# A change to a kernel

A Trainium2 kernel in Tile for eight cores. Each change is traced through the code before it is run; then its result is given, and at the end why.

## The inputs

From the reference program:

~~~python
D_MODEL = 2048
BATCH = 1
SEQ = 256
DEPTH = 1
MIX_WIDTH = D_MODEL
GDN_WIDTH = MIX_WIDTH // 2
POOL_WIDTH = MIX_WIDTH - GDN_WIDTH
GDN_HEAD_DIM = 128
GDN_HEADS = GDN_WIDTH // GDN_HEAD_DIM
CONV_K = 4
CHUNK = 64
POOL_WINDOWS = (2, 4, 8, 16)
POOL_GROUPS = len(POOL_WINDOWS)
POOL_GROUP_DIM = POOL_WIDTH // POOL_GROUPS
MEM_LEN = 256
XATTN_HEADS = 4
XATTN_HEAD_DIM = D_MODEL // XATTN_HEADS
D_FF = 4 * D_MODEL
IN_COLS = 4 * GDN_WIDTH + 2 * GDN_HEADS + POOL_WIDTH
DEEPNORM_ALPHA = (2.0 * DEPTH) ** 0.25
DEEPNORM_BETA = (8.0 * DEPTH) ** -0.25
LN_EPS = 1e-5
NORM_EPS = 1e-6
kernel_name = "hybrid_gdn_pool_deepnorm_layer"
~~~

The reference program's inputs, by name, type and shape, before any split over the cores:

~~~text
x: bfloat16 [1, 256, 2048]
mem: bfloat16 [1, 256, 2048]
w_in: bfloat16 [1, 2048, 5136]
conv_w: bfloat16 [1, 4, 3072]
a_log: bfloat16 [1, 8]
dt_bias: bfloat16 [1, 8]
gdn_norm_w: bfloat16 [1, 128]
pool_w: bfloat16 [1, 4, 256, 256]
pool_scale: bfloat16 [1, 1024]
w_out: bfloat16 [1, 2048, 2048]
ln1_g: bfloat16 [1, 2048]
ln1_b: bfloat16 [1, 2048]
xq_w: bfloat16 [1, 2048, 2048]
xk_w: bfloat16 [1, 2048, 2048]
xv_w: bfloat16 [1, 2048, 2048]
xo_w: bfloat16 [1, 2048, 2048]
ln2_g: bfloat16 [1, 2048]
ln2_b: bfloat16 [1, 2048]
w_up: bfloat16 [1, 2048, 8192]
w_down: bfloat16 [1, 8192, 2048]
ln3_g: bfloat16 [1, 2048]
ln3_b: bfloat16 [1, 2048]
~~~

## The kernel

This version passes the check below. Parts that the changes do not touch are left out, as marked.

~~~python
import math
import numpy as np
import ml_dtypes
import concourse.bass as bass
from concourse import mybir
BF = mybir.dt.bfloat16
F32 = mybir.dt.float32
ACT = mybir.ActivationFunctionType
ALU = mybir.AluOpType
AX = mybir.AxisListType
ALPHA = 2.0 ** 0.25
LN_EPS = 1e-5
# ... lines 13 to 32 left out
def _pack(parts, dt):
    offs, cols, o = {}, [], 0
# ... lines 35 to 40 left out
def _tables():
# ... lines 42 to 64 left out
    sc = np.zeros((128, 2))
    sc[0:16:2, 0] = 1.0 / 2048
    sc[1:16:2, 1] = 1.0 / 2048
    fp["selc"] = sc
    tf, foffs = _pack(fp, np.float32)
    core = np.zeros((8, 128, 10), np.float32)
    band = np.zeros((8, 256, 256), np.float32)
    t = np.arange(256)
    for k in range(8):
        core[k, :, k] = 1.0
        core[k, :, 8 + k % 2] = 1.0
        win = 2 << (k // 2)
        m = (t[:, None] <= t[None, :]) & (t[:, None] > t[None, :] - win)
        band[k] = m / np.minimum(t[None, :] + 1, win) - np.eye(256)
    return tb, offs, tf, foffs, core, band.astype(ml_dtypes.bfloat16), np.eye(128).astype(ml_dtypes.bfloat16)
def kernel(tc, ins, outs):
# ... lines 81 to 84 left out
    tf_d = nc.inline_tensor(tf, name="tbl_f")
    core_d = nc.inline_tensor(core_np, name="tbl_core")
    band_d = nc.inline_tensor(band_np, name="tbl_band")
    pid = nc.sync.partition_id()
    pair = nc.s_assert_within(pid >> 1, 0, 3)
    V, S, G, T = nc.vector, nc.scalar, nc.gpsimd, nc.tensor
    dma, gdma = nc.sync.dma_start, nc.gpsimd.dma_start
    ET = mybir.EngineType
    def copyS(out, in_, scale=1.0):
        return S.activation(out, in_, ACT.Identity, scale=scale)
    def copyV(out, in_):
        return V.tensor_copy(out, in_)
    def mm(out, lhsT, rhs, start=True, stop=True):
# ... lines 98 to 108 stand in the diff
                q[0] -= 1
            n -= 1
    def drain():
        while units or posts:
            fill(1)
    def job(fns, post, lag=4):
# ... lines 115 to 121 stand in the diff
            tc.manual_schedule(engines={ET.PE, ET.Activation, ET.DVE, ET.Pool, ET.SP}):
        def bankF(nm):
            return psF.tile([128, 512], F32, name=nm, tag="F")
        def bankC(nm):
            return psC.tile([128, 512], F32, name=nm, tag="C")
        def bankT(nm):
            return psT.tile([128, 1024], BF, name=nm, tag="T")
        identt = per.tile([128, 128], BF, name="identt")
        tbl = per.tile([128, tb.shape[1]], BF, name="tbl")
        tfl = per.tile([128, tf.shape[1]], F32, name="tfl")
        cor = per.tile([128, 10], F32, name="cor")
        ident = identt[:]
        def cb(k, p=128):
            o, n = offs[k]
            return tbl[0:p, o:o + n]
        def cf(k, p=128):
            o, n = foffs[k]
            return tfl[0:p, o:o + n]
        def bc(ap, n):
            return ap.unsqueeze(1).to_broadcast([128, n, 128])
        epc = per.tile([128, 4], F32, name="epc")
        S.preload_act_table_set("natural_log_exp_and_others")
        for n, e in enumerate((NORM_EPS, NORM_EPS, LN_EPS, 1.0)):
            V.memset(epc[:, n:n + 1], e)
        E_L2, E_RMS, E_LN, E_ONE = range(4)
        def powr(out, in_, eps, p):
            S.activation(out, in_, ACT.Ln, bias=epc[:, eps:eps + 1])
            S.activation(out, out, ACT.Exp, scale=p)
        wout = per.tile([128, 16, 256], BF, name="wout", tag="w3")
        xo = per.tile([128, 16, 256], BF, name="xo", tag="w2")
        wq = [per.tile([128, 16, 256], BF, name=f"wq{a}", tag=f"w{a}") for a in range(2)]
        Ka = per.tile([128, 8, 2, 256], BF, name="Ka")
        Va = per.tile([128, 8, 2, 256], BF, name="Va")
        U = per.tile([128, 8, 256], BF, name="U")
        Mg = per.tile([128, 8, 256], BF, name="Mg")
        Mp = per.tile([128, 8, 256], BF, name="Mp")
        H1 = per.tile([128, 16, 130], BF, name="H1")
        S1 = per.tile([16, 256], F32, name="S1")
        S2 = per.tile([16, 256], F32, name="S2")
        PT = per.tile([128, 8, 2, 128], BF, name="PT")
        H2 = per.tile([128, 16, 258], BF, name="H2")
        res = per.tile([128, 512], BF, name="res")
        rcv = [per.tile([128, 512], BF, name=f"rcv{j}") for j in range(8)]
        FG = [per.tile([128, 8, 256], BF, name=f"FG{j}") for j in range(2)]
        cols = per.tile([128, 128], F32, name="cols")
        xown = per.tile([128, 2, 256], BF, name="xown")
        Kh = per.tile([128, 4, 256], BF, name="Kh")
        lnr = per.tile([8, 4, 256], BF, name="lnr")
        shared = [Ka, Va, Mg, Mp, H1, S1, S2, PT, H2, res] + rcv + FG
        cctx = tc.collective(replica_groups=GROUPS, shared_outs=[t[:] for t in shared], sems=len(shared))
        with cctx as cc:
            sem_of = {id(t): cc.sems[n] for n, t in enumerate(shared)}
            def bcast(dst, src, tile_, **pat):
                s = sem_of[id(tile_)]
                inc = cc.remote_dma_broadcast_einops(dst, src, remote_sem=s, **pat)
                cc.wait_inc(s, inc, acquire=[dst])
            early = tc.sbuf_pool(name="early", bufs=1)
            ep = early.__enter__()
            wkt = {n: ep.tile([128, 16, 128], BF, name="w_" + n) for n in "kvqz"}
            wp = ep.tile([128, 16, 256], BF, name="wp")
# ... lines 182 to 188 stand in the diff
            pw = ep.tile([128, 2, 128], BF, name="pw")
            win = ins["w_in"][0]
            def wcols(start, n):
# ... lines 192 to 223 stand in the diff
                for j in range(8):
# ... lines 225 to 255 stand in the diff
            bas = ep.tile([128, 4], F32, name="bas")
            V.reduce_sum(bas[:], ba[:], AX.X)
            sc1f = ep.tile([128, 2], F32, name="sc1f")
            copyS(sc1f[:], sc1[:])
            bav = bas[:].rearrange("p (h c) -> p c h", c=2)
            sp = ep.tile([128, 2], F32, name="sp")
            spu = ep.tile([128, 6], F32, name="spu")
            V.tensor_scalar(spu[:, 0:2], bav[:, 1, :], sc1f[:, 1:2], None, ALU.add)
            V.tensor_scalar(spu[:, 2:4], spu[:, 0:2], -1.0, None, ALU.mult)
            V.tensor_tensor(spu[:, 2:4], spu[:, 0:2], spu[:, 2:4], ALU.min)
            ea = ep.tile([128, 1], F32, name="ea")
# ... lines 267 to 272 stand in the diff
            V.tensor_scalar(beta[:], beta[:], 1.0, None, ALU.add)
            V.reciprocal(beta[:], beta[:])
            V.tensor_scalar(nbeta[:], beta[:], -1.0, None, ALU.mult)
            V.scalar_tensor_tensor(sp[:], spu[:, 0:2], 0.0, spu[:, 4:6], ALU.max, ALU.add)
            graw = ep.tile([128, 2], F32, name="graw")
            V.tensor_scalar(graw[:], sp[:], ea[:], -1.0, ALU.mult, ALU.mult)
# ... lines 279 to 285 stand in the diff
                V.tensor_scalar(dB[:, h, :], ident, nbeta[:, h:h + 1], None, ALU.mult)
            eg = ep.tile([128, 4], F32, name="eg")
            S.activation(eg[:, 0:2], graw[:], ACT.Exp)
            V.tensor_tensor(eg[:, 2:4], eg[:, 0:2], nbeta[:], ALU.mult)
            MC = ep.tile([128, 2, 128], BF, name="MC")
            gB = ep.tile([128, 2, 128], BF, name="gB")
# ... lines 292 to 351 stand in the diff
            mm(p2[:, 0:128], gB[:, 1, :], cb("tri"), False, True)
            for e, (m, c) in enumerate((("low", 0), ("tri", 1))):
                mm(p2[:, 128 + e:129 + e], cb(m), ghl[:, c:c + 1], True, False)
                mm(p2[:, 128 + e:129 + e], cb(m), ghl[:, 2 + c:3 + c], False, True)
            MB = ep.tile([128, 2, 128], BF, name="MB")
            bes = ep.tile([128, 1], F32, name="bes")
# ... lines 358 to 394 stand in the diff
                state["ssq"] = norm("q", bankF)
            vb = ep.tile([128, 2, 128], BF, name="vb")
            def vtr():
                t = bankT("tr")
                for h in range(2):
                    T.transpose(t[:, h * 128:(h + 1) * 128], yy["v"][:, h * 128:(h + 1) * 128], ident)
                state["vt"] = t
            def vbs():
                for h in range(2):
                    V.tensor_scalar(vb[:, h, :], state["vt"][:, h * 128:(h + 1) * 128], beta[:, h:h + 1], None, ALU.mult)
            kdec = ep.tile([128, 128], BF, name="kdec")
            kbe = ep.tile([128, 128], BF, name="kbe")
            def ktr():
                t = bankT("tr")
                for h in range(2):
                    T.transpose(t[:, h * 128:(h + 1) * 128], kn[:, h * 128:(h + 1) * 128], ident)
                state["kt"] = t
            def kds():
                V.tensor_scalar(kdec[:], state["kt"][:, 0:128], ex2[:, 128:129], None, ALU.mult)
                V.tensor_scalar(kbe[:], state["kt"][:, 128:256], bes[:], None, ALU.mult)
            aT = ep.tile([128, 2, 128], BF, name="aT")
            qe = ep.tile([128, 128], BF, name="qe")
            def aqm():
                aq = bankF("aqp")
                for h in range(2):
                    hs = slice(h * 128, (h + 1) * 128)
                    mm(aq[:, hs], kn[:, hs], state["qn"][:, hs])
                state["aq"] = aq
            def aqs():
                V.scalar_tensor_tensor(aT[:], state["aq"][:, 0:256].rearrange("p (a b) -> p a b", a=2), sc, MB[:], ALU.mult, ALU.mult)
# ... lines 425 to 432 stand in the diff
            def ppm(h, kt):
                if kt == 0:
                    state["pp", h] = bankF("pp")
                mm(state["pp", h][:, 0:256], xT[:, kt, h * 128:(h + 1) * 128], wp[:, kt, :], kt == 0, kt == 15)
            def bandm(ct, h):
                if ct == 0 and h == 0:
                    state["pq"] = bankF("pq")
                mm(state["pq"][:, ct * 256:(ct + 1) * 256], pt_[:, h, ct * 128:(ct + 1) * 128], band[:, h, :], h == 0, h == 1)
            def pwm(ct):
                if ct == 0:
                    state["pm"] = bankF("pm")
                mm(state["pm"][:, 0:256], pw[:, ct, :], pld[:, ct, :], ct == 0, ct == 1)
            def pmpost():
                S.activation(mx[:], state["pm"][:, 0:256], ACT.Identity, scale=col(13))
                bcast(Mp[:], mx[:], Mp, repeat="R p f -> S p R f")
            def mtr(b, h, j):
                if j == 0:
                    state["mt"] = bankT("tr")
                for e in range(2):
                    kt = b * 8 + j + e
                    T.transpose(state["mt"][:, (j + e) * 128:(j + e + 1) * 128], mb[:, h, kt * 128:(kt + 1) * 128], ident)
            def mtpost(b, h):
                t = state["mt"]
                return lambda: evac(1, memT[:, b * 8:(b + 1) * 8, h * 128:(h + 1) * 128], t[:].rearrange("p (j c) -> p j c", j=8))
            kvs = ep.tile([128, 2, 2, 256], BF, name="kvs")
# ... lines 458 to 480 stand in the diff
                    evac(1, memT[:, b * 8:(b + 1) * 8, h * 128:(h + 1) * 128], state["mtb"].pop(0)[:].rearrange("p (j c) -> p j c", j=8))
                last = us[-1]
                def l2():
# ... lines 484 to 498 stand in the diff
            FILL = 5
            for s in lv:
                nxt = ep.tile([128, 2, 2, 128], BF, name="XX", tag="XX", bufs=2)
                ypt = ep.tile([128, 2, 128], BF, name="Yt", tag="Yt", bufs=2)
                for h in range(2):
                    yp = bankC("yp")
                    mm(yp[:, 0:128], ident, ident, True, False)
                    mm(yp[:, 0:128], AT[s][:, h, :], cur[h][:, 0, :], False, True)
                    cp(h, ypt[:, h, :], yp[:, 0:128])
                fill(FILL)
                for h in range(2):
                    xp = bankC("xp")
# ... lines 511 to 517 left out
                fill(FILL)
                cur = [nxt[:, 0], nxt[:, 1]]
            while "qn" not in state or "aq" not in state:
                fill(1)
            fill(5)
            uw = bankC("uw")
# ... lines 524 to 527 left out
            copyV(u1[:], uw[:, 0:128])
            copyS(nw2[:], uw[:, 128:256], scale=-1.0)
            fill(5)
            s1p = bankC("s1p")
            mm(s1p[:, 0:128], kdec[:], u1[:])
            s1 = ep.tile([128, 128], BF, name="s1")
            copyV(s1[:], s1p[:, 0:128])
            vnp = bankC("vnp")
            op = bankC("op")
            mm(vnp[:, 0:128], cur[1][:, 1, :], vb[:, 1, :], True, False)
            fill(5)
            mm(vnp[:, 0:128], nw2[:], s1[:], False, True)
            vn = ep.tile([128, 128], BF, name="vn")
            copyV(vn[:], vnp[:, 0:128])
            mm(op[:, 0:128], u1[:], aT[:, 0, :])
            mm(op[:, 128:256], s1[:], qe[:], True, False)
            fill(5)
            mm(op[:, 128:256], vn[:], aT[:, 1, :], False, True)
            osq = ep.tile([128, 256], BF, name="osq")
            S.activation(osq[:], op[:, 0:256], ACT.Square)
            ozz = ep.tile([128, 256], BF, name="ozz")
            V.tensor_tensor(ozz[:], op[:, 0:256], zz[:], ALU.mult)
            fill(5)
            msp = bankC("msp")
            mm(msp[:, 0:256], cb("mean128"), osq[:])
            rms = ep.tile([128, 256], F32, name="rms", tag="rs")
            powr(rms[:], msp[:, 0:256], E_RMS, -0.5)
            og = ep.tile([128, 256], BF, name="og")
# ... lines 556 to 582 stand in the diff
                for r in range(8):
                    mm(ph[i][:, 0:256], wout[:, r, i * 128:(i + 1) * 128], Mg[:, r, :], False, r == 7)
                V.scalar_tensor_tensor(h1p[:, i, :], xown[:, i, :], ALPHA, ph[i][:, 0:256], ALU.mult, ALU.add)
                S.activation(sq1[:, i, :], h1p[:, i, :], ACT.Square)
                V.tensor_scalar(src1[:, 0:2, i, 0:128], h1p[:, i, :].rearrange("p (t c) -> p t c", t=2), col(16 + i), None, ALU.mult)
            s1v = src1[:, :, :, 0:128]
            copyV(s1v[:, 2:4], s1v[:, 0:2])
            G.tensor_copy(s1v[:, 4:6], s1v[:, 0:2])
# ... lines 591 to 611 stand in the diff
            V.scalar_tensor_tensor(s1o[:], S1[:, 128:256], cor[0:16, 9:10], s1o[:], ALU.mult, ALU.add)
            pcs = bankC("pcs")
            mm(pcs[:, 0:128], cf("selm", 16), s1o[:])
            mm(pcs[:, 128:256], cf("selv", 16), s1o[:])
            mm(pcs[:, 256:258], s1o[:], cf("selc", 16))
            nmo = lp.tile([128, 128], F32, name="nmo")
            sdo = lp.tile([128, 128], F32, name="sdo")
            mv = lp.tile([128, 8], F32, name="mv")
# ... lines 620 to 622 left out
            powr(sdo[:], sdo[:], E_LN, 0.5)
            copyV(mv[:, 0:2], pcs[:, 256:258])
            V.tensor_tensor(mv[:, 2:3], mv[:, 0:1], mv[:, 0:1], ALU.mult)
            V.tensor_tensor(mv[:, 3:4], mv[:, 1:2], mv[:, 2:3], ALU.subtract)
            powr(mv[:, 5:6], mv[:, 3:4], E_LN, -0.5)
            V.tensor_scalar(mv[:, 5:6], mv[:, 5:6], 512.0 ** -0.5, None, ALU.mult)
            qT = lp.tile([128, 4, 128], BF, name="qT")
            for hc in range(4):
                pq_ = (bankF if hc % 2 else bankC)("pq")
                for kt in range(16):
                    mm(pq_[:, 0:130], wq[hc // 2][:, kt, (hc % 2) * 128:(hc % 2 + 1) * 128], H1[:, kt, :], kt == 0, kt == 15)
                gq = lp.tile([128, 2], F32, name="gq", tag="gq", bufs=2)
                qa = lp.tile([128, 128], F32, name="qa", tag="qa", bufs=2)
                copyS(gq[:], pq_[:, 128:130])
                V.scalar_tensor_tensor(qa[:], sdo[:], gq[:, 1:2], pq_[:, 0:128], ALU.mult, ALU.add)
                V.scalar_tensor_tensor(qT[:, hc, :], nmo[:], gq[:, 0:1], qa[:], ALU.mult, ALU.add)
            pS = bankC("pS")
            for hc in range(4):
                mm(pS[:, 0:256], qT[:, hc, :], Kh[:, hc, :], hc == 0, hc == 3)
            smx = lp.tile([128, 4], F32, name="smx")
            V.reduce_max(smx[:, 0:1], pS[:, 0:256], AX.X)
            V.tensor_scalar(smx[:, 1:2], smx[:, 0:1], mv[:, 5:6], -1.0, ALU.mult, ALU.mult)
            Pe = lp.tile([128, 256], F32, name="Pe")
            S.activation(Pe[:], pS[:, 0:256], ACT.Exp, bias=smx[:, 1:2], scale=mv[:, 5:6], accum_out=smx[:, 2:3])
            V.reciprocal(smx[:, 3:4], smx[:, 2:3])
            Pn = lp.tile([128, 256], BF, name="Pn")
            V.tensor_scalar(Pn[:], Pe[:], smx[:, 3:4], None, ALU.mult)
            t = bankT("tr")
            for m in range(2):
                T.transpose(t[:, m * 128:(m + 1) * 128], Pn[:, m * 128:(m + 1) * 128], ident)
# ... lines 653 to 658 stand in the diff
                    for ht in range(4):
                        mm(pu[:, mt * 256:(mt + 1) * 256], Va[:, 2 * hm + ht // 2, ht % 2, mt * 128:(mt + 1) * 128],
                           xo[:, 4 * hm + ht, :], ht == 0, ht == 3)
                evac(hm, U[:, 2 * hm:2 * hm + 2, :].rearrange("p a b -> p (a b)"), pu[:])
            def bstats(stt, nm):
                pb = bankC("pb")
                mm(pb[:, 0:256], cf("selm", 16), stt[:])
                mm(pb[:, 256:512], cf("selv", 16), stt[:])
                m = lp.tile([128, 256], F32, name=nm + "m")
                v = lp.tile([128, 256], F32, name=nm + "v")
                copyV(m[:], pb[:, 0:256])
                V.tensor_tensor(v[:], m[:], m[:], ALU.mult)
                V.scalar_tensor_tensor(v[:], v[:], -1.0, pb[:, 256:512], ALU.mult, ALU.add)
                return m, v
            m1, v1 = bstats(S1, "b1")
            r1 = lp.tile([128, 256], F32, name="r1")
            powr(r1[:], v1[:], E_LN, -0.5)
            ah1 = lp.tile([128, 2, 256], F32, name="ah1")
            agb = lp.tile([128, 4], F32, name="agb")
            V.tensor_scalar(agb[:], cols[:, 16:20], ALPHA, None, ALU.mult)
            for i in range(2):
                E = V if i == 0 else G
                E.tensor_tensor(ah1[:, i, :], h1p[:, i, :], m1[:], ALU.subtract)
                E.tensor_tensor(ah1[:, i, :], ah1[:, i, :], r1[:], ALU.mult)
                E.tensor_scalar(ah1[:, i, :], ah1[:, i, :], agb[:, i:i + 1], agb[:, 2 + i:3 + i], ALU.mult, ALU.add)
            for n in range(4):
                pl = bankF("pl")
                mm(pl[:, 0:256], cb("spread", 8), lnr[:, n, :])
                evac(n, lnb[:, n, :], pl[:, 0:256])
            h2p = lp.tile([128, 2, 256], BF, name="h2p")
            sq2 = lp.tile([128, 2, 256], BF, name="sq2")
            src2 = lp.tile([128, 2, 258], BF, name="src2")
            copyV(src2[:, :, 256:258], cols[:, 20:24].rearrange("p (g i) -> p i g", g=2))
            for i in range(2):
                px = bankC("px")
                n = 0
                for hm in range(4):
                    for mt in range(2):
                        mm(px[:, 0:256], U[:, 2 * hm + mt, i * 128:(i + 1) * 128], PT[:, 2 * hm:2 * hm + 2, mt, :], n == 0, n == 7)
                        n += 1
                V.tensor_tensor(h2p[:, i, :], px[:, 0:256], ah1[:, i, :], ALU.add)
                V.tensor_scalar(src2[:, i, 0:256], h2p[:, i, :], col(20 + i), None, ALU.mult)
                S.activation(sq2[:, i, :], h2p[:, i, :], ACT.Square)
            bcast(H2[:].rearrange("p (r i) c -> p r (i c)", r=8), src2[:].rearrange("p i c -> p (i c)"), H2, repeat="R p f -> S p R f")
            stats(h2p, sq2, S2, "st2")
            t = bankT("tr")
            for th in range(2):
                for i in range(2):
                    T.transpose(t[:, th * 256 + i * 128:th * 256 + (i + 1) * 128], h2p[:, i, th * 128:(th + 1) * 128], ident)
            srcr = lp.tile([128, 512], BF, name="srcr")
            copyS(srcr[:], t[:, 0:512])
            bcast(res[:], srcr[:], res, rearrange="R (S p) f -> S (R p) f")
            m2, v2 = bstats(S2, "b2")
            nm2 = lp.tile([128, 256], F32, name="nm2")
# ... lines 713 to 718 stand in the diff
                pu = (bankF if f % 2 else bankC)("pup")
                for kt in range(16):
                    mm(pu[:, 0:258], wup[f // 2][:, kt, (f % 2) * 128:(f % 2 + 1) * 128], H2[:, kt, :], kt == 0, kt == 15)
                gw = lp.tile([128, 2], F32, name="gw", tag="gw", bufs=3)
                copyS(gw[:], pu[:, 256:258])
                ta = lp.tile([128, 256], F32, name="ta", tag="ta", bufs=3)
                V.scalar_tensor_tensor(ta[:], sd2[:], gw[:, 1:2], pu[:, 0:256], ALU.mult, ALU.add)
                V.scalar_tensor_tensor(ta[:], nm2[:], gw[:, 0:1], ta[:], ALU.mult, ALU.add)
                V.scalar_tensor_tensor(ff[:, f, :], ta[:], 0.0, ta[:], ALU.max, ALU.mult)
            resf = lp.tile([128, 2, 2], F32, name="resf")
            jk = lp.tile([128, 256], F32, name="jk", tag="jk", bufs=2)
            for th in range(2):
                rv = res[:, th * 256:(th + 1) * 256]
                V.reduce_sum(resf[:, th, 0:1], rv, AX.X)
                S.activation(jk[:], rv, ACT.Square, accum_out=resf[:, th, 1:2])
            pr = bankC("pr")
            mm(pr[:, 0:4], cf("rowm"), resf[:].rearrange("p a b -> p (a b)"))
            rm = lp.tile([128, 2, 2], F32, name="rm")
            copyV(rm[:].rearrange("p a b -> p (a b)"), pr[:, 0:4])
            rr = lp.tile([128, 2, 4], F32, name="rr")
            r2 = []
            for th in range(2):
                V.tensor_tensor(rr[:, th, 0:1], rm[:, th, 0:1], rm[:, th, 0:1], ALU.mult)
                V.tensor_tensor(rr[:, th, 1:2], rm[:, th, 1:2], rr[:, th, 0:1], ALU.subtract)
                powr(rr[:, th, 2:3], rr[:, th, 1:2], E_LN, -0.5)
                powr(rr[:, th, 3:4], rr[:, th, 1:2], E_LN, -1.0)
                r = lp.tile([128, 256], F32, name=f"r2_{th}")
                V.tensor_scalar(r[:], res[:, th * 256:(th + 1) * 256], rm[:, th, 0:1], rr[:, th, 2:3], ALU.subtract, ALU.mult)
                G.tensor_tensor(r[:], r[:], lnb[:, 0, :], ALU.mult)
                G.tensor_tensor(r[:], r[:], lnb[:, 1, :], ALU.add)
# ... lines 749 to 759 left out
            for th in range(2):
# ... lines 761 to 779 left out
                fin = lp.tile([128, 256], BF, name=f"fin{th}")
# ... lines 781 to 786 left out
~~~

## The check

Each version is built for the chip and then run in the instruction-level simulator with its race detector on. The run must end, and the outputs must be finite and agree with the reference within bounds. A version can fail by a data race, a semaphore race, a deadlock, NaN or inf, wrong values, a read of memory that it has not written, or a refusal by the build. The simulator fills memory that was never written with NaN and refuses most reads of bytes that still belong to an earlier tile. Tile gives a tile its slot at its first write; tiles of one tag take their slots in the order in which the code first writes them, while other ready work may be reordered; a deadlock over slots is found when the kernel is built.

## Change 1, to the kernel above

~~~diff
--- before.py
+++ after.py
@@ -98,11 +98,15 @@
         return T.matmul(out, lhsT, rhs, start=start, stop=stop)
     def evac(n, out, in_):
         (copyS if n % 2 else copyV)(out, in_)
+    def gate(ap):
+        G.memset(ap, 0.0)
     units, posts = [], []
     def fill(n):
         while n > 0 and (units or posts):
-            if posts and (posts[0][0] <= 0 or not units):
-                posts.pop(0)[1]()
+            due = [q for q in posts if q[0] <= 0 or not units]
+            if due:
+                posts.remove(due[0])
+                due[0][1]()
                 continue
             units.pop(0)()
             for q in posts:
@@ -115,7 +119,8 @@
         last = fns[-1]
         def tail():
             last()
-            posts.append([lag, post])
+            for n, p in enumerate(post if isinstance(post, list) else [post]):
+                posts.append([lag + 3 * n, p])
         units.extend(fns[:-1] + [tail])
     with tc.sbuf_pool(name="per", bufs=1) as per, tc.psum_pool(name="psF", bufs=2) as psF, \
             tc.psum_pool(name="psT", bufs=2) as psT, tc.psum_pool(name="psC", bufs=4) as psC, \
@@ -182,7 +187,8 @@
             xT = ep.tile([128, 16, 256], BF, name="xT")
             xb = ep.tile([128, 2, 2048], BF, name="xb", tag="s0")
             memT = ep.tile([128, 16, 256], BF, name="memT")
-            xk = ep.tile([128, 16, 256], BF, name="xk", tag="xkv")
+            xk = ep.tile([128, 16, 256], BF, name="xk")
+            xv = ep.tile([128, 16, 256], BF, name="xv")
             wba = ep.tile([128, 16, 16], BF, name="wba")
             rows = ep.tile([128, 128], BF, name="rows")
             band = ep.tile([128, 2, 256], BF, name="band")
@@ -192,32 +198,26 @@
                 return win[:, bass.ds(start, n)].rearrange("(j p) c -> p j c", p=128)
             def wload(t, nm):
                 dma(out=t, in_=ins[nm][0].rearrange("(j p) c -> p j c", p=128))
+            sc1 = per.tile([128, 2], BF, name="sc1")
+            G.memset(rows[:], 0.0)
             dma(out=identt[:], in_=id_d[:, :])
             for b in range(2):
                 for h in range(2):
                     dma(out=xb[:, h, b * 1024:(b + 1) * 1024], in_=ins["x"][0, h * 128:(h + 1) * 128, b * 1024:(b + 1) * 1024])
-            dma(out=wba[:], in_=win[:, 4096:4112].rearrange("(j p) c -> p j c", p=128))
-            G.memset(rows[:], 0.0)
+            for j in range(2):
+                dma(out=wkt["k"][:, 8 * j:8 * j + 8, :], in_=win[j * 1024:(j + 1) * 1024, bass.ds(pid * 128 + 1024, 128)].rearrange("(j p) c -> p j c", p=128))
             dma(out=rows[0:12, :], in_=ins["conv_w"][0].rearrange("k (s c) -> k s c", s=3)[:, :, bass.ds(pid * 128, 128)])
             dma(out=cor[:], in_=core_d[bass.ds(pid, 1), :, :].rearrange("o p c -> (o p) c"))
-            for j in range(2):
-                dma(out=wkt["k"][:, 8 * j:8 * j + 8, :], in_=win[j * 1024:(j + 1) * 1024, bass.ds(pid * 128 + 1024, 128)].rearrange("(j p) c -> p j c", p=128))
-            sc1 = per.tile([128, 2], BF, name="sc1")
+            gdma(out=wba[:], in_=win[:, 4096:4112].rearrange("(j p) c -> p j c", p=128))
+            gdma(out=sc1[:, 0:1], in_=ins["a_log"][0:1, :].partition_broadcast(128))
+            gdma(out=sc1[:, 1:2], in_=ins["dt_bias"][0:1, :].partition_broadcast(128))
             gdma(out=rows[12:13, :], in_=ins["gdn_norm_w"][0:1, :])
             gdma(out=rows[13:14, :], in_=ins["pool_scale"][0:1, :])
             for n, nm in enumerate(("ln1_g", "ln1_b")):
                 gdma(out=rows[16 + 2 * n:18 + 2 * n, :], in_=ins[nm][0].rearrange("(a b) -> a b", b=128))
             for n, nm in enumerate(("ln2_g", "ln2_b")):
                 dma(out=rows[20 + 2 * n:22 + 2 * n, :], in_=ins[nm][0, bass.ds(pid * 256, 256)].rearrange("(a b) -> a b", b=128))
-            gdma(out=sc1[:, 0:1], in_=ins["a_log"][0:1, :].partition_broadcast(128))
-            gdma(out=sc1[:, 1:2], in_=ins["dt_bias"][0:1, :].partition_broadcast(128))
             dma(out=tbl[:], in_=tb_d[:, :])
-            dma(out=wkt["v"][:], in_=wcols(pid * 128 + 2048, 128))
-            dma(out=wkt["q"][:], in_=wcols(pid * 128, 128))
-            dma(out=wkt["z"][:], in_=wcols(pid * 128 + 3072, 128))
-            dma(out=wp[:], in_=wcols(pair * 256 + 4112, 256))
-            dma(out=band[:], in_=band_d[bass.ds(pid, 1), :, :].rearrange("o (h p) c -> p (o h) c", p=128))
-            dma(out=pw[:], in_=ins["pool_w"][0, 0].rearrange("(j p) c -> p j c", p=128))
             mb = ep.tile([128, 2, 2048], BF, name="mb", tag="s0")
             def tgroup(src, dst, b, h, n):
                 t = bankT("tr")
@@ -225,31 +225,83 @@
                     kt = b * 8 + j
                     T.transpose(t[:, j * 128:(j + 1) * 128], src[:, h, kt * 128:(kt + 1) * 128], ident)
                 evac(n, dst[:, b * 8:(b + 1) * 8, h * 128:(h + 1) * 128], t[:].rearrange("p (j c) -> p j c", j=8))
+            for b in range(2):
+                for h in range(2):
+                    tgroup(xb, xT, b, h, h)
+            yy, pads, pps, sqs = {}, {}, {}, {}
+            def pj(n, kt, pool=bankF):
+                if kt == 0:
+                    pps[n] = pool("pj")
+                mm(pps[n][:, 0:256], wkt[n][:, kt, :], xT[:, kt, :], kt == 0, kt == 15)
+            def padc(n):
+                copyV(pads[n][:, 3:259], pps[n][:, 0:256])
+            for n in "kvq":
+                pads[n] = ep.tile([128, 259], BF, name="pad_" + n)
+                G.memset(pads[n][:, 0:3], 0.0)
+            for kt in range(16):
+                pj("k", kt, bankC)
+            t = bankT("tr")
+            T.transpose(t[:, 0:128], rows[:], ident)
+            copyS(cols[:], t[:, 0:128])
+            padc("k")
+            def col(n):
+                return cols[:, n:n + 1]
+            dg = ep.tile([128, 12, 128], BF, name="dg")
+            def taps(s, E):
+                for j in range(4):
+                    E.tensor_scalar(dg[:, 4 * s + j, :], ident, col(3 * j + s), None, ALU.mult)
+            taps(1, V)
             pba = bankC("pba")
-            for b in range(2):
-                for h in range(2):
-                    tgroup(xb, xT, b, h, h)
             for h in range(2):
                 for kt in range(16):
                     mm(pba[:, h * 16:(h + 1) * 16], xT[:, kt, h * 128:(h + 1) * 128], wba[:, kt, :], kt == 0, kt == 15)
             for h in range(2):
                 dma(out=mb[:, h, :], in_=ins["mem"][0, h * 128:(h + 1) * 128, :])
             wload(xk[:], "xk_w")
+            dma(out=wkt["v"][:], in_=wcols(pid * 128 + 2048, 128))
+            dma(out=wkt["q"][:], in_=wcols(pid * 128, 128))
+            dma(out=wkt["z"][:], in_=wcols(pid * 128 + 3072, 128))
+            dma(out=wp[:], in_=wcols(pair * 256 + 4112, 256))
+            dma(out=band[:], in_=band_d[bass.ds(pid, 1), :, :].rearrange("o (h p) c -> p (o h) c", p=128))
+            dma(out=pw[:], in_=ins["pool_w"][0, 0].rearrange("(j p) c -> p j c", p=128))
             wload(wout[:], "w_out")
+            wload(xv[:], "xv_w")
             dma(out=xown[:], in_=xT[:, bass.ds(pid * 2, 2), :])
-            gdma(out=tfl[:], in_=tf_d[:, :])
-            for n, nm in enumerate(("ln2_g", "ln2_b", "ln3_g", "ln3_b")):
-                gdma(out=lnr[:, n, :], in_=ins[nm][0].rearrange("(a b) -> a b", a=8))
-            t = bankT("tr")
-            T.transpose(t[:, 0:128], rows[:], ident)
-            copyS(cols[:], t[:, 0:128])
-            def col(n):
-                return cols[:, n:n + 1]
-            dg = ep.tile([128, 12, 128], BF, name="dg")
-            def taps(s):
-                for j in range(4):
-                    G.tensor_scalar(dg[:, 4 * s + j, :], ident, col(3 * j + s), None, ALU.mult)
-            taps(1)
+            def cv(n, s, j, pool=bankF):
+                if j == 0:
+                    pps[n] = pool("pc")
+                mm(pps[n][:, 0:256], dg[:, 4 * s + j, :], pads[n][:, j:j + 256], j == 0, j == 3)
+            ths = {}
+            def silu(n, fin=None):
+                def a():
+                    ths[n] = ep.tile([128, 256], F32, name="th", tag="th", bufs=2)
+                    S.activation(ths[n][:], pps[n][:, 0:256], ACT.Exp, scale=-1.0)
+                def b():
+                    S.activation(ths[n][:], ths[n][:], ACT.Ln, bias=epc[:, E_ONE:E_ONE + 1])
+                def c():
+                    S.activation(ths[n][:], ths[n][:], ACT.Exp, scale=-1.0)
+                    yy[n] = ep.tile([128, 256], BF, name="y_" + n)
+                    V.tensor_tensor(yy[n][:], pps[n][:, 0:256], ths[n][:], ALU.mult)
+                    if fin:
+                        fin()
+                return [a, b, c]
+            def square(n):
+                sqs[n] = ep.tile([128, 256], BF, name="sq_" + n)
+                V.tensor_tensor(sqs[n][:], yy[n][:], yy[n][:], ALU.mult)
+            def norm(n, pool):
+                ss = pool("ss")
+                mm(ss[:, 0:256], cb("ones"), sqs[n][:])
+                return ss
+            def l2n(n, ss):
+                rs = ep.tile([128, 256], F32, name="rs_" + n, tag="rs")
+                powr(rs[:], ss[:, 0:256], E_L2, -0.5)
+                o = ep.tile([128, 256], BF, name="n_" + n)
+                V.tensor_tensor(o[:], yy[n][:], rs[:], ALU.mult)
+                return o
+            ks = silu("k")
+            for j in range(4):
+                cv("k", 1, j, bankC)
+            ks[0]()
             ba = ep.tile([128, 4, 8], F32, name="ba")
             V.tensor_tensor(ba[:], pba[:, 0:32].rearrange("p (a b) -> p a b", b=8),
                             cor[:, 0:8].unsqueeze(1).to_broadcast([128, 4, 8]), ALU.mult)
@@ -267,6 +319,7 @@
             beta = ep.tile([128, 2], F32, name="beta")
             S.activation(ea[:], sc1f[:, 0:1], ACT.Exp)
             S.activation(beta[:], bav[:, 0, :], ACT.Exp, scale=-1.0)
+            ks[1]()
             S.activation(spu[:, 4:6], spu[:, 2:4], ACT.Exp)
             S.activation(spu[:, 4:6], spu[:, 4:6], ACT.Ln, bias=epc[:, E_ONE:E_ONE + 1])
             nbeta = ep.tile([128, 2], F32, name="nbeta")
@@ -279,7 +332,9 @@
             ghl = ep.tile([128, 4], BF, name="ghl")
             copyV(ghl[:, 0:2], graw[:])
             V.tensor_tensor(ghl[:, 2:4], graw[:], ghl[:, 0:2], ALU.subtract)
-            gN = ep.tile([128, 4, 128], BF, name="gN")
+            ks[2]()
+            square("k")
+            gN = ep.tile([128, 4, 128], BF, name="gN", tag="gN")
             V.tensor_tensor(gN[:], bc(cb("low"), 4), ghl[:].unsqueeze(2).to_broadcast([128, 4, 128]), ALU.mult)
             dB = ep.tile([128, 2, 128], BF, name="dB")
             for h in range(2):
@@ -292,60 +347,15 @@
             for h in range(2):
                 G.tensor_scalar(MC[:, h, :], cb("m1"), eg[:, 2 + h:3 + h], None, ALU.mult)
             G.tensor_tensor(gB[:], bc(cb("ones"), 2), ghl[:].rearrange("p (l h) -> p l h", h=2)[:, :, 1:2].to_broadcast([128, 2, 128]), ALU.mult)
-            yy, pads, pps, sqs = {}, {}, {}, {}
-            for n in "kvq":
-                pads[n] = ep.tile([128, 259], BF, name="pad_" + n)
-                G.memset(pads[n][:, 0:3], 0.0)
-            def pj(n, kt, pool=bankF):
-                if kt == 0:
-                    pps[n] = pool("pj")
-                mm(pps[n][:, 0:256], wkt[n][:, kt, :], xT[:, kt, :], kt == 0, kt == 15)
-            def padc(n):
-                copyV(pads[n][:, 3:259], pps[n][:, 0:256])
-            def cv(n, s, j, pool=bankF):
-                if j == 0:
-                    pps[n] = pool("pc")
-                mm(pps[n][:, 0:256], dg[:, 4 * s + j, :], pads[n][:, j:j + 256], j == 0, j == 3)
-            def silu(n, eng):
-                th = ep.tile([128, 256], F32, name="th", tag="th", bufs=2)
-                y = ep.tile([128, 256], BF, name="y_" + n)
-                S.activation(th[:], pps[n][:, 0:256], ACT.Exp, scale=-1.0)
-                if eng:
-                    G.tensor_scalar(th[:], th[:], 1.0, None, ALU.add)
-                    V.reciprocal(th[:], th[:])
-                else:
-                    powr(th[:], th[:], E_ONE, -1.0)
-                V.tensor_tensor(y[:], pps[n][:, 0:256], th[:], ALU.mult)
-                yy[n] = y
-            def square(n):
-                sqs[n] = ep.tile([128, 256], BF, name="sq_" + n)
-                V.tensor_tensor(sqs[n][:], yy[n][:], yy[n][:], ALU.mult)
-            def norm(n, pool):
-                ss = pool("ss")
-                mm(ss[:, 0:256], cb("ones"), sqs[n][:])
-                return ss
-            def l2n(n, ss):
-                rs = ep.tile([128, 256], F32, name="rs_" + n, tag="rs")
-                powr(rs[:], ss[:, 0:256], E_L2, -0.5)
-                o = ep.tile([128, 256], BF, name="n_" + n)
-                V.tensor_tensor(o[:], yy[n][:], rs[:], ALU.mult)
-                return o
-            for kt in range(16):
-                pj("k", kt, bankC)
-            padc("k")
             p1 = bankC("p1")
             for h in range(2):
                 mm(p1[:, h * 128:(h + 1) * 128], gN[:, h, :], cb("tri"), True, False)
                 mm(p1[:, h * 128:(h + 1) * 128], gN[:, 2 + h, :], cb("tri"), False, True)
-            for j in range(4):
-                cv("k", 1, j, bankC)
             mm(p1[:, 256:512], cb("ones"), dB[:].rearrange("p a b -> p (a b)"))
             ex1 = ep.tile([128, 2, 128], BF, name="ex1")
             S.activation(ex1[:].rearrange("p a b -> p (a b)"), p1[:, 0:256], ACT.Exp)
             MA = ep.tile([128, 2, 128], BF, name="MA")
             V.tensor_tensor(MA[:].rearrange("p a b -> p (a b)"), ex1[:].rearrange("p a b -> p (a b)"), p1[:, 256:512], ALU.mult)
-            silu("k", False)
-            square("k")
             sc = 128.0 ** -0.5
             p2 = bankC("p2")
             mm(p2[:, 0:128], gB[:, 0, :], cb("tri"), True, False)
@@ -358,37 +368,9 @@
             qe_row = ep.tile([128, 128], BF, name="qe_row")
             ex2 = ep.tile([128, 130], F32, name="ex2")
             G.tensor_tensor(MB[:], ex1[:], bc(cb("tri"), 2), ALU.mult)
-            taps(2)
-            taps(0)
+            taps(2, G)
+            taps(0, G)
             kp, state = {}, {}
-            def silu_u(n):
-                return lambda: silu(n, True)
-            job([lambda kt=kt: pj("v", kt) for kt in range(16)], lambda: padc("v"))
-            fill(8)
-            ss = norm("k", bankC)
-            fill(5)
-            kn = l2n("k", ss)
-            KKp = bankC("KKp")
-            for h in range(2):
-                hs = slice(h * 128, (h + 1) * 128)
-                mm(KKp[:, hs], kn[:, hs], kn[:, hs])
-            KK = ep.tile([128, 2, 128], BF, name="KK")
-            copyV(KK[:].rearrange("p a b -> p (a b)"), KKp[:, 0:256])
-            LT = ep.tile([128, 2, 128], BF, name="LT")
-            V.tensor_tensor(LT[:], KK[:], MA[:], ALU.mult)
-            XX = ep.tile([128, 2, 2, 128], BF, name="XX0", tag="XX", bufs=2)
-            tmpx = ep.tile([128, 2, 2, 128], BF, name="tmpx")
-            V.tensor_tensor(tmpx[:, :, 0, :], KK[:], MC[:], ALU.mult)
-            V.tensor_tensor(tmpx[:, :, 1, :], LT[:], bc(cb("mt1"), 2), ALU.mult)
-            V.tensor_tensor(XX[:].rearrange("p a b c -> p (a b) c"), tmpx[:].rearrange("p a b c -> p (a b) c"), bc(ident, 4), ALU.add)
-            lv = (2, 4, 8, 16, 32, 64)
-            AT = {s: ep.tile([128, 2, 128], BF, name=f"AT{s}") for s in lv}
-            for s in lv:
-                (V if s == 2 else G).tensor_tensor(AT[s][:], LT[:], bc(cb(f"mt{s}"), 2), ALU.mult)
-            fill(3)
-            S.activation(ex2[:], p2[:, 0:130], ACT.Exp)
-            V.tensor_tensor(bes[:], beta[:, 1:2], ex2[:, 129:130], ALU.mult)
-            G.tensor_scalar(qe_row[:], ex2[:, 0:128], sc, None, ALU.mult)
             def setq():
                 state["qn"] = l2n("q", state["ssq"])
             def ssq():
@@ -425,8 +407,7 @@
                 G.tensor_tensor(qe[:], state["qn"][:, 128:256], qe_row[:], ALU.mult)
             zz = ep.tile([128, 256], BF, name="zz")
             def zpost():
-                silu("z", True)
-                G.tensor_scalar(zz[:], yy["z"][:], col(12), None, ALU.mult)
+                V.tensor_scalar(zz[:], yy["z"][:], col(12), None, ALU.mult)
             pt_ = ep.tile([128, 2, 256], BF, name="pt_")
             pld = ep.tile([128, 2, 256], BF, name="pld")
             mx = ep.tile([128, 256], BF, name="mx")
@@ -458,23 +439,13 @@
             def kvm(w, i, kt):
                 if i == 0 and kt == 0:
                     state["pk", w] = bankF("pk")
-                mm(state["pk", w][:, i * 256:(i + 1) * 256], (xk, state.get("xv"))[w][:, kt, i * 128:(i + 1) * 128], memT[:, kt, :], kt == 0, kt == 15)
+                mm(state["pk", w][:, i * 256:(i + 1) * 256], (xk, xv)[w][:, kt, i * 128:(i + 1) * 128], memT[:, kt, :], kt == 0, kt == 15)
             def kvpost(w):
                 evac(w + 1, kvs[:, w].rearrange("p a b -> p (a b)"), state["pk", w][:])
                 t_ = (Ka, Va)[w]
                 bcast(t_[:], kvs[:, w], t_, repeat="R p a f -> S p R a f")
                 if w == 0:
                     dma(out=Kh[:].rearrange("p (a b) c -> p a b c", a=2), in_=Ka[:, bass.ds(pair * 2, 2), :, :])
-            job([lambda kt=kt: pj("q", kt) for kt in range(16)], lambda: padc("q"))
-            job([lambda j=j: cv("v", 2, j) for j in range(4)], silu_u("v"))
-            job([ktr], kds)
-            job([lambda kt=kt: pj("z", kt) for kt in range(16)], zpost)
-            job([lambda j=j: cv("q", 0, j) for j in range(4)], lambda: (silu("q", True), square("q")))
-            job([vtr], vbs)
-            job([lambda kt=kt: ppm(0, kt) for kt in range(16)], lambda: copyS(pt_[:, 0, :], state["pp", 0][:, 0:256]))
-            job([ssq], setq)
-            job([lambda kt=kt: ppm(1, kt) for kt in range(16)], lambda: copyS(pt_[:, 1, :], state["pp", 1][:, 0:256]))
-            job([aqm], aqs)
             def memjob(b, h):
                 us = [lambda j=j: mtr(b, h, j) for j in range(0, 8, 2)]
                 def post():
@@ -484,15 +455,53 @@
                     last()
                     state.setdefault("mtb", []).append(state["mt"])
                 job(us[:-1] + [l2], post, 2)
-            memjob(0, 0)
+            for b in range(2):
+                for h in range(2):
+                    memjob(b, h)
+            kvu = [[lambda w=w, i=i, kt=kt: kvm(w, i, kt) for i in range(2) for kt in range(16)] for w in range(2)]
+            fill(6)
+            ss = norm("k", bankC)
+            fill(5)
+            kn = l2n("k", ss)
+            KKp = bankC("KKp")
+            for h in range(2):
+                hs = slice(h * 128, (h + 1) * 128)
+                mm(KKp[:, hs], kn[:, hs], kn[:, hs])
+            KK = ep.tile([128, 2, 128], BF, name="KK")
+            copyV(KK[:].rearrange("p a b -> p (a b)"), KKp[:, 0:256])
+            LT = ep.tile([128, 2, 128], BF, name="LT")
+            V.tensor_tensor(LT[:], KK[:], MA[:], ALU.mult)
+            XX = ep.tile([128, 2, 2, 128], BF, name="XX0", tag="XX", bufs=2)
+            tmpx = ep.tile([128, 2, 2, 128], BF, name="tmpx", tag="gN")
+            V.tensor_tensor(tmpx[:, :, 0, :], KK[:], MC[:], ALU.mult)
+            V.tensor_tensor(tmpx[:, :, 1, :], LT[:], bc(cb("mt1"), 2), ALU.mult)
+            V.tensor_tensor(XX[:].rearrange("p a b c -> p (a b) c"), tmpx[:].rearrange("p a b c -> p (a b) c"), bc(ident, 4), ALU.add)
+            lv = (2, 4, 8, 16, 32, 64)
+            AT = {s: ep.tile([128, 2, 128], BF, name=f"AT{s}") for s in lv}
+            for s in lv:
+                (V if s == 2 else G).tensor_tensor(AT[s][:], LT[:], bc(cb(f"mt{s}"), 2), ALU.mult)
+            fill(3)
+            S.activation(ex2[:], p2[:, 0:130], ACT.Exp)
+            V.tensor_tensor(bes[:], beta[:, 1:2], ex2[:, 129:130], ALU.mult)
+            G.tensor_scalar(qe_row[:], ex2[:, 0:128], sc, None, ALU.mult)
+            job([ktr], kds)
+            job(kvu[0], lambda: kvpost(0))
+            job([lambda kt=kt: pj("v", kt) for kt in range(16)], lambda: padc("v"))
+            job([lambda kt=kt: pj("q", kt) for kt in range(16)], lambda: padc("q"))
+            job([lambda j=j: cv("v", 2, j) for j in range(4)], silu("v"))
+            job([lambda kt=kt: pj("z", kt) for kt in range(16)], silu("z", zpost))
+            job([lambda j=j: cv("q", 0, j) for j in range(4)], silu("q", lambda: square("q")))
+            job([vtr], vbs)
+            job([lambda kt=kt: ppm(0, kt) for kt in range(16)], lambda: copyS(pt_[:, 0, :], state["pp", 0][:, 0:256]))
+            job([ssq], setq)
+            job([lambda kt=kt: ppm(1, kt) for kt in range(16)], lambda: copyS(pt_[:, 1, :], state["pp", 1][:, 0:256]))
+            job([aqm], aqs)
+            job(kvu[1][:6], lambda: None)
             job([lambda ct=ct, h=h: bandm(ct, h) for ct in range(2) for h in range(2)],
                 lambda: copyS(pld[:].rearrange("p a b -> p (a b)"), state["pq"][:]))
-            memjob(0, 1)
-            memjob(1, 0)
+            job(kvu[1][6:12], lambda: None)
             job([lambda ct=ct: pwm(ct) for ct in range(2)], pmpost)
-            memjob(1, 1)
-            kvu = [[lambda w=w, i=i, kt=kt: kvm(w, i, kt) for i in range(2) for kt in range(16)] for w in range(2)]
-            job(kvu[0], lambda: kvpost(0))
+            job(kvu[1][12:], lambda: kvpost(1))
             cur = [XX[:, 0], XX[:, 1]]
             def cp(h, out, in_):
                 (copyV if h == 0 else copyS)(out, in_)
@@ -556,27 +565,38 @@
             V.tensor_tensor(og[:], ozz[:], rms[:], ALU.mult)
             bcast(Mg[:], og[:], Mg, repeat="R p f -> S p R f")
             wqv = ins["xq_w"][0].rearrange("(j p) (a c) -> p a j c", p=128, a=2)
+            gate(wq[0][0:1, 0, 0:1])
             for a in range(2):
                 dma(out=wq[a][:], in_=wqv[:, a])
-            xv = ep.tile([128, 16, 256], BF, name="xv", tag="xkv")
-            state["xv"] = xv
-            wload(xv[:], "xv_w")
             wload(xo[:], "xo_w")
+            gdma(out=tfl[:], in_=tf_d[:, :])
+            for n, nm in enumerate(("ln2_g", "ln2_b", "ln3_g", "ln3_b")):
+                gdma(out=lnr[:, n, :], in_=ins[nm][0].rearrange("(a b) -> a b", a=8))
             drain()
+            early.__exit__(None, None, None)
+            latec = tc.sbuf_pool(name="late", bufs=1, reuse_waits="tile")
+            lp = latec.__enter__()
+            wup = [lp.tile([128, 16, 256], BF, name=f"wup{j}") for j in range(4)]
+            wdn = []
+            def ldup(j):
+                dma(out=wup[j][:], in_=ins["w_up"][0, :, j * 256:(j + 1) * 256].rearrange("(j p) c -> p j c", p=128))
+            def lddn(j):
+                wdn.append(per.tile([128, 8, 512], BF, name=f"wdn{j}", tag=f"w{(0, 1, 3, 2)[j]}"))
+                dma(out=wdn[j][:], in_=ins["w_down"][0, :, j * 512:(j + 1) * 512].rearrange("(j p) c -> p j c", p=128))
             ph = [bankC("ph"), bankC("ph")]
             for i in range(2):
                 for r in range(8):
                     mm(ph[i][:, 0:256], wout[:, 8 + r, i * 128:(i + 1) * 128], Mp[:, r, :], r == 0, False)
-            h1p = per.tile([128, 2, 256], BF, name="h1p")
-            src1 = per.tile([128, 8, 2, 130], BF, name="src1")
-            sq1 = per.tile([128, 2, 256], BF, name="sq1")
+            h1p = lp.tile([128, 2, 256], BF, name="h1p")
+            src1 = lp.tile([128, 8, 2, 130], BF, name="src1")
+            sq1 = lp.tile([128, 2, 256], BF, name="sq1")
             copyV(src1[:, :, :, 128:130], cols[:, 16:20].rearrange("p (g i) -> p i g", g=2).unsqueeze(1).to_broadcast([128, 8, 2, 2]))
             def stats(hp_, sq, dst, nm):
                 ps = bankF("st")
                 for i in range(2):
                     mm(ps[0:2, 0:256], cb("e01")[:, 0:2], hp_[:, i, :], i == 0, False)
                     mm(ps[0:2, 0:256], cb("e01")[:, 2:4], sq[:, i, :], False, i == 1)
-                st = per.tile([2, 256], F32, name=nm)
+                st = lp.tile([2, 256], F32, name=nm)
                 copyV(st[:], ps[0:2, 0:256])
                 bcast(dst[:], st[:], dst, repeat="R p f -> S (R p) f")
             for i in range(2):
@@ -591,21 +611,10 @@
             S.activation(s1v[:, 6:8], s1v[:, 0:2], ACT.Identity)
             bcast(H1[:].rearrange("p (r i) c -> p r (i c)", r=8), src1[:].rearrange("p s i c -> p s (i c)"), H1, rearrange="R p S f -> S p R f")
             stats(h1p, sq1, S1, "st1")
-            job(kvu[1], lambda: kvpost(1))
-            drain()
-            early.__exit__(None, None, None)
-            latec = tc.sbuf_pool(name="late", bufs=1, reuse_waits="tile")
-            lp = latec.__enter__()
-            wup = [lp.tile([128, 16, 256], BF, name=f"wup{j}") for j in range(4)]
-            wdn = []
             ff = lp.tile([128, 8, 256], BF, name="ff")
             lnb = lp.tile([128, 4, 256], F32, name="lnb")
-            def ldup(j):
-                dma(out=wup[j][:], in_=ins["w_up"][0, :, j * 256:(j + 1) * 256].rearrange("(j p) c -> p j c", p=128))
-            def lddn(j):
-                wdn.append(per.tile([128, 8, 512], BF, name=f"wdn{j}", tag=f"w{(0, 1, 3, 2)[j]}"))
-                dma(out=wdn[j][:], in_=ins["w_down"][0, :, j * 512:(j + 1) * 512].rearrange("(j p) c -> p j c", p=128))
-            for j in range(4):
+            gate(wup[0][0:1, 0, 0:1])
+            for j in range(2):
                 ldup(j)
             s1o = lp.tile([16, 128], F32, name="s1o")
             V.tensor_scalar(s1o[:], S1[:, 0:128], cor[0:16, 8:9], None, ALU.mult)
@@ -653,6 +662,8 @@
             PTs = lp.tile([128, 256], BF, name="PTs")
             copyV(PTs[:], t[:, 0:256])
             bcast(PT[:].rearrange("p r a b -> p r (a b)"), PTs[:], PT, repeat="R p f -> S p R f")
+            gate(wup[2][0:1, 0, 0:1])
+            ldup(2)
             for hm in range(4):
                 pu = bankF("pu")
                 for mt in range(2):
@@ -713,6 +724,8 @@
             sd2 = lp.tile([128, 256], F32, name="sd2")
             V.tensor_scalar(nm2[:], m2[:], -1.0, None, ALU.mult)
             powr(sd2[:], v2[:], E_LN, 0.5)
+            gate(wup[3][0:1, 0, 0:1])
+            ldup(3)
             for j in range(4):
                 lddn(j)
             for f in range(8):
~~~

### Trace

1. The diff, hunk by hunk.
 - A `gate` helper is added: a Pool memset of one element. `fill` now takes any due post, and `job` accepts a list of posts at lags 4, 7, 10.
 - `xk` and `xv` get their own early tiles; tag `xkv` goes.
 - The loads are reordered. The wba, a_log and dt_bias loads go on the Pool queue, and the `rows` memset moves earlier.
 - The k projection, taps, conv and silu move earlier, silu is split in three parts, and `tmpx` shares tag `gN`.
 - The mem jobs run first and the job list is reordered. kv job 1 is cut 6/6/20, and `zz` moves from Pool to Vector.
 - The tfl and lnr loads move to after the wq and xo loads. `late` opens earlier; `h1p`, `src1`, `sq1` and the stats tiles move from `per` to `late`. The wup loads are split behind gates.

2. Space. Early gains 128x16x256 bf16, or 8192 bytes per partition, and loses 1024 by `gN`/`tmpx`, for +7168. `per` loses 1024 (`h1p`) + 8·2·130·2 = 4160 (`src1`) + 1024 (`sq1`) + 2·1024 (two [2,256] F32) = 8256. So per+early falls by 1088. Late gains what `per` lost, so per+late is unchanged. PSUM stays 2+2+4 = 8 banks.

3. Numbering the units. Each mem job has 4 units, so four jobs give 1 to 16. `fill(6)`, `fill(5)`, `fill(3)` use 14 of them. Then: ktr 17; kv0 18-49; pj v 50-65; pj q 66-81; cv v 82-85; pj z 86-101; cv q 102-105; vtr 106; ppm0 107-122; ssq 123; ppm1 124-139; aqm 140; kv1a 141-146; bandm 147-150; kv1b 151-156; pwm 157-158; kv1c 159-178. A post of lag L is decremented in its tail unit too, so it is issued after tail+L-1.

4. Tag T (2 slots). Mem tiles are first written at 1, 5, 9, 13. Their evacuations come after 5, 9, 13 and 17. Unit 9 needs the first evacuation, 13 needs the second, and ktr at 17 needs the third. Each is emitted earlier. kvm at 18 reads `memT` after the fourth evacuation, which is popped before unit 18. `state["mt"]` is overwritten by the next job, but `l2` saved it in `mtb`, popped in order.

5. Tag F (2 slots): pk0 18, pj v 50, pj q 66, pc v 82, pj z 86, pc q 102, pp0 107, ss 123, pp1 124, aq 140, pk1 141, pq 147, pm 157. pj q needs pk0's `kvpost` (after 52). pc v needs `padc("v")` (after 68). pj z needs `padc("q")` (after 84). pc q needs the last silu part of v (after 94). All hold.

6. Can pp0 at 107 lock up? It needs pj z's slot, and the reader is part c of silu z, with lag 10 from tail 101, so after 110. PE therefore blocks at 107 on an instruction emitted later. This is a cycle if ACT or DVE, before that reader, holds something waiting on PE work after 107. The chain's copies would do that if a fill ended between 107 and 110. The printed level loop has 6 levels with two `fill(FILL)` each: 14 + 60 = 74. Next comes `while "qn" not in state or "aq" not in state: fill(1)`, which runs from 75 to 140 with no chain instruction between. Inside 107 to 110 the posts are silu z part b, silu q part a (reads cv q, 105), vbs (reads vtr, 106). None needs PE after 106. Lines 511 to 517 are left out; nothing printed puts a fill there. The cycle does not form.

7. The later F slots. pp1 at 124 needs pp0's copy, after 125, inside the same run. aq at 140 needs `setq`, after 126. pk1 at 141 needs pp1's copy, after 142: `fill(5)` covers 141-145 and starts directly after the while loop, so nothing of the chain lies between. pq at 147 needs `aqs`, after 143. pm at 157 needs the pld copy, after 153, in the 151-155 fill. pk1 holds one slot until `kvpost(1)` in `drain`, while pq and pm rotate through the other; the stats tiles come after `drain`. No slot wait is circular.

8. Tag C (4 slots) order: pj k, pba, pc k, p1, p2, ss, KKp, then the chain. p2 needs `padc("k")`; ss needs pba's `ba` read; KKp needs `ks[2]`; the first yp needs MA's read of p1. Each is written in the code before the tile it frees.

9. Split silu data. Tag `th` has 2 slots, in order k, v, z, q. z's part a (after 104) reuses k's, done; q's part a (after 108) reuses v's, done after 94. vtr at 106 reads `yy["v"]`, set after 94. ssq at 123 reads `sqs["q"]`, set after 114. Values: exp(-ln(1+exp(-x))) is the sigmoid, so the result is as before. `zz` on Vector takes a bf16 SBUF input and an fp32 [128,1] scalar: legal.

10. kv job 1 cut in parts: `kvu[1]` keeps the order i=0 kt 0-15, then i=1. The start flag of i=1 clears the bank's bits after group 0 is complete; the Trainium skill's PSUM page says the data stays. Other tiles have other banks, so interleaving is harmless.

11. Moved loads. `rows` is memset before every partial DMA into it. `sc1` is loaded before `sc1f`. `cols` is copied before `taps(1, V)`. `tfl` and `lnr` first appear in printed readers at `cf("selm", 16)` and the spread matmul, both after the new load. `tmpx` waits for the p1 matmuls, already emitted. `mb` waits for the xb transposes, emitted before its DMA.

12. Gates. `G.memset(ap, 0.0)` writes one bf16 SBUF element: legal on Pool. The DMA that follows overwrites the whole tile, so the zero vanishes, and Tile orders the two writes. SP then waits for Pool; Pool's earlier work depends on PE, ACT and DVE work emitted earlier, not on SP's later loads. wup[1] needs no gate, being tracked by itself.

13. Early exit. It now stands before the ph matmuls. Do later lines read early tiles? They use `wout`, `Mp`, `Mg`, `xown`, `cols`, `cor`, `tbl`: all `per`. `og`, `mx` and `kvs` are still being sent, but `late` is opened with `reuse_waits="tile"`, so overlapping tiles wait for those reads; all posts are drained first. `lddn` follows the `wq`, `wout` and `xo` writes of its tags.

14. Weighing. Riskiest is pp0's first write before silu z part c is emitted; it is closed by the while loop running 75 to 140 without chain instructions. No stale read, unfed name or space overrun was found. The forecast is a pass, with some doubt about the left-out lines in the level loop.

Verdict before the run: it passes the check (chance of passing: 83 in 100).

### Result

The version passed the check.

## Why change 1 passed

A near version read memory that it had not written, or went out of bounds:

~~~text
concourse.bass_interp.WorkerFailure: Worker process crashed during simulation: 1 (exit code 1), 2 (exit code 1), 3 (exit code 1), 4 (exit code 1), 5 (exit code 1), 6 (exit code 1), 7 (exit code 1), 8 (exit code 1)
Worker 1 raised RuntimeError: Attempt to read data for sbuf tensor pt__404 (id: 90) accessed memory that's uninitialized
(The other workers' errors are in this exception's `raised`, and on stderr.)
~~~

From that version to this one:

~~~diff
--- before.py
+++ after.py
@@ -497,9 +497,10 @@
             job([lambda kt=kt: ppm(1, kt) for kt in range(16)], lambda: copyS(pt_[:, 1, :], state["pp", 1][:, 0:256]))
             job([aqm], aqs)
+            job(kvu[1][:6], lambda: None)
             job([lambda ct=ct, h=h: bandm(ct, h) for ct in range(2) for h in range(2)],
                 lambda: copyS(pld[:].rearrange("p a b -> p (a b)"), state["pq"][:]))
-            job(kvu[1][:8], lambda: None)
+            job(kvu[1][6:12], lambda: None)
             job([lambda ct=ct: pwm(ct) for ct in range(2)], pmpost)
-            job(kvu[1][8:], lambda: kvpost(1))
+            job(kvu[1][12:], lambda: kvpost(1))
             cur = [XX[:, 0], XX[:, 1]]
             def cp(h, out, in_):
~~~

What the near version broke is the distance between writing `pt_` and reading it. `job([lambda kt=kt: ppm(1, kt) for kt in range(16)], lambda: copyS(pt_[:, 1, :], state["pp", 1][:, 0:256]))` ends at unit 139. Its post has lag 4, and the tail unit itself counts one off, so the copy is issued only after unit 142.

In the near version `bandm` stood directly behind `aqm` (unit 140), so its four units were 141 to 144. Unit 142 is `bandm(0, 1)`, which reads `pt_[:, 1, ...]` before the copy is in the code. Tile orders a reader after writers already traced, so nothing supplied the bytes. This fits the message's `pt__404` "accessed memory that's uninitialized"; the message names only the tensor, but by this count `bandm(0, 1)` is the only printed read of `pt_[:, 1]` placed before the copy.

Here `job(kvu[1][:6], lambda: None)` puts six units, 141 to 146, in between. `bandm` starts at 147, and its first `h = 1` read is unit 148, after the copy at 142. Likewise `kvu[1][6:12]` takes 151 to 156: the `pld` copy is issued after 153 and `pwm` reads it at 157. The deciding rule, post order against unit order, comes from the code of `fill` and `job`.

On a chip. No chip run of this version is shown, and a pass in the simulator leaves that open.

The trace in hindsight. The forecast was right, but its reasons are incomplete. Step 3's numbering (ppm1 124-139, bandm 147-150) decides the case, and step 7 gives the copy as "after 142". These were used only for PSUM slots: no step compares the `pt_` write with `bandm`'s read, so step 14's claim that no stale read was found was not earned, and its "Riskiest is pp0's first write" missed the place that broke nearby.

Step 1 is false as an account of the change: "The wba, a_log and dt_bias loads go on the Pool queue"; `a_log` and `dt_bias` were already `gdma`, and only `wba` changes queue.

Step 6 rested on left-out lines in the level loop. The pass settles that doubt for the build and the simulator.

To carry over. When units of a deferred work list are reordered, compare for each SBUF tile the unit after which its delayed copy is issued (tail plus lag minus one) with the first unit that reads it, as well as checking PSUM slots.
